# A change to a kernel

A Trainium2 kernel in raw Bass. Each change is traced through the code before it is run; then its result is given, and at the end why.

## The inputs

From the reference program:

~~~python
D_MODEL = 1024
BATCH = 1
SEQ = 1024
DEPTH = 1
DEC_BATCH = 8
DEC_SEQ = 8
PAST_LEN = 8192
PAGE_SIZE = 128
D_MIX = D_MODEL
W_A = D_MIX // 2
W_B = D_MIX - W_A
H_A = 8
H_B = 8
HD_B = W_B // H_B
D_IN = 2 * W_A + 2 * W_B
D_FF = 4 * D_MODEL
CONV_A_WIDTH = 31
CONV_B_WIDTH = 4
RG_C = 8.0
EPS = 1e-6
kernel_name = "hymba_conformer_rglru_adaln_decoder_step"
_drawn_inputs = setup_inputs
def setup_inputs(seed: int = 0) -> dict:
    key = jax.random.key(seed)
    ks = jax.random.split(key, 40)
    f32 = jnp.float32
    def nrm(k, shape, scale):
        return jax.random.normal(k, shape, f32) * scale
    u = jax.random.uniform(ks[0], (DEPTH, W_B), f32, 0.9, 0.999)
    a_base = u ** (1.0 / RG_C)
    lru_lambda = jnp.log(a_base) - jnp.log1p(-a_base)
    return {
        "x_prompt": nrm(ks[1], (BATCH, SEQ, D_MODEL), 1.0),
        "x_sample": nrm(ks[2], (DEC_BATCH, DEC_SEQ, D_MODEL), 1.0),
        "c_prompt": nrm(ks[3], (BATCH, D_MODEL), 1.0),
        "c_sample": nrm(ks[4], (DEC_BATCH, D_MODEL), 1.0),
        "state_conv_a": nrm(ks[5], (DEPTH, DEC_BATCH, CONV_A_WIDTH - 1, W_A), 1.0),
        "state_conv_b": nrm(ks[6], (DEPTH, DEC_BATCH, CONV_B_WIDTH - 1, W_B), 1.0),
        "state_lru_h": nrm(ks[7], (DEPTH, DEC_BATCH, W_B), 0.5),
        "w_ada": nrm(ks[8], (DEPTH, D_MODEL, 6 * D_MODEL), D_MODEL ** -0.5),
        "b_ada": nrm(ks[9], (DEPTH, 6 * D_MODEL), 0.02),
        "g_mix": 1.0 + nrm(ks[10], (DEPTH, D_MODEL), 0.02),
        "w_in": nrm(ks[11], (DEPTH, D_MODEL, D_IN), D_MODEL ** -0.5),
        "b_in": nrm(ks[12], (DEPTH, D_IN), 0.02),
        "conv_a_w": nrm(ks[13], (DEPTH, CONV_A_WIDTH, W_A), CONV_A_WIDTH ** -0.5),
        "conv_a_b": nrm(ks[14], (DEPTH, W_A), 0.02),
        "ln_a_g": 1.0 + nrm(ks[15], (DEPTH, W_A), 0.02),
        "ln_a_b": nrm(ks[16], (DEPTH, W_A), 0.02),
        "conv_b_w": nrm(ks[17], (DEPTH, CONV_B_WIDTH, W_B), CONV_B_WIDTH ** -0.5),
        "conv_b_b": nrm(ks[18], (DEPTH, W_B), 0.02),
        "w_gate_a": nrm(ks[19], (DEPTH, H_B, HD_B, HD_B), HD_B ** -0.5),
        "b_gate_a": nrm(ks[20], (DEPTH, W_B), 0.02),
        "w_gate_x": nrm(ks[21], (DEPTH, H_B, HD_B, HD_B), HD_B ** -0.5),
        "b_gate_x": nrm(ks[22], (DEPTH, W_B), 0.02),
        "lru_lambda": lru_lambda,
        "w_out": nrm(ks[23], (DEPTH, D_MIX, D_MODEL), D_MIX ** -0.5),
        "g_ffn": 1.0 + nrm(ks[24], (DEPTH, D_MODEL), 0.02),
        "w_up": nrm(ks[25], (DEPTH, D_MODEL, D_FF), D_MODEL ** -0.5),
        "w_down": nrm(ks[26], (DEPTH, D_FF, D_MODEL), D_FF ** -0.5),
        "g_final": 1.0 + nrm(ks[27], (D_MODEL,), 0.02),
    }
def setup_inputs(seed=0):
    import zlib
    import numpy as np
    out = dict(_drawn_inputs(seed))
    spreads = {}
    factors = {'g_mix': 2.956,
     'conv_a_b': 8.0,
     'ln_a_g': 22.406,
     'ln_a_b': 23.601,
     'b_gate_a': 8.0,
     'b_gate_x': 8.0,
     'g_ffn': 3.649,
     'g_final': 9.787}
    for name, (base, spread) in spreads.items():
        noise = np.random.default_rng([zlib.crc32(name.encode()), seed]).standard_normal(out[name].shape)
        drawn = base * np.exp(spread * noise) if base else spread * noise
        out[name] = __import__('jax').numpy.asarray(drawn.astype(out[name].dtype))
    for name, factor in factors.items():
        out[name] = (out[name] * factor).astype(out[name].dtype)
    return out
~~~

## The kernel

This version passes the check below. Parts that the changes do not touch are left out, as marked.

~~~python
from contextlib import ExitStack
import concourse.bass as bass
from concourse import mybir
F32 = mybir.dt.float32
F32R = mybir.dt.float32r
ALU = mybir.AluOpType
ACT = mybir.ActivationFunctionType
AX = mybir.AxisListType
P = 128
D = 1024
KD = D // P
SEQ = 1024
NB, TB = 8, 8
SMP = NB * TB
TOK = SEQ + SMP
NT = SEQ // P + 1
WA = 512
J = WA // P
KA, KB = 31, 4
# ... lines 20 to 22 left out
CH = 384
NC = 3
CW = [CH, CH, TOK - 2 * CH]
# ... lines 26 to 35 left out
C_BIN, C_BADA, C_GMIX, C_GFFN, C_CAB, C_LNG, C_LNB, C_CBB, C_BGA, C_BGX, C_LAM, C_CBW = (
    0, 16, 64, 72, 80, 84, 88, 92, 96, 100, 104, 108)
N_PAR = C_CBW + KB * J
M_SHM, M_SCM, M_GTM, M_SHF, M_SCF, M_GTF = (8 * i for i in range(6))
GW = 512
# ... lines 41 to 46 stand in the diff
def trunk(nc, x_prompt, x_sample, c_prompt, c_sample, state_conv_a, state_conv_b, state_lru_h,
          w_ada, b_ada, g_mix, w_in, b_in, conv_a_w, conv_a_b, ln_a_g, ln_a_b, conv_b_w, conv_b_b,
# ... lines 49 to 51 left out
    with ctx:
        def sb(name, shape, dt=F32):
            return ctx.enter_context(nc.sbuf_tensor(name, shape, dt))
        def shared(*layouts):
            out = {}
            for n, layout in enumerate(layouts):
                scope = ExitStack()
                for name, shape, dt in layout:
                    out[name] = scope.enter_context(nc.sbuf_tensor(name, shape, dt))
                if n < len(layouts) - 1:
                    scope.close()
                else:
                    ctx.push(scope)
            return out
        def sem(name):
            return ctx.enter_context(nc.semaphore(name))
        ident = sb("ident", [P, P])
        mean_w = sb("mean_w", [P, P])
        par = sb("par", [P, N_PAR])
        caw = sb("caw", [P, KA * J])
        mod = sb("mod", [P, 48, 9])
# ... lines 73 to 76 left out
        c_t = sb("c_t", [P, KD, 9])
# ... lines 78 to 81 left out
        sp = sb("sp", [P, 5, J])
        eps = sb("eps", [P, 1])
        ssq = sb("ssq", [P, 3, NT])
        h0_a = sb("h0_a", [P, NB])
        raw = sb("raw", [P, 2, D])
        tail_b = sb("tail_b", [P, J, NB * (KB - 1)])
        tail_bp = sb("tail_bp", [P, J, KB - 1])
# ... lines 89 to 97 stand in the diff
                    [("x2", [P, NT, D], F32)])
        conv_a, smp_prod, gel, x2 = rx["conv_a"], rx["smp_prod"], rx["gel"], rx["x2"]
        rh = shared([("ada0", [P, ADA0, KD, GW], F32)],
                    [("tmp_a", [P, KD, TOK], F32), ("tmp_b", [P, KD, TOK], F32)],
                    [("act_hi", [P, KD, TOK], F32R), ("act_lo", [P, KD, TOK], F32R)])
        ada0, act_hi, act_lo = rh["ada0"], rh["act_hi"], rh["act_lo"]
        tmp_a, tmp_b = rh["tmp_a"], rh["tmp_b"]
# ... lines 105 to 113 left out
        lru, ga, rec, sg, wb_hi, wb_lo = (rw[n] for n in ("lru", "ga", "rec", "sg", "wb_hi", "wb_lo"))
# ... lines 115 to 120 left out
        wg, rstd, gt_p, gt_s = rg["wg"], rg["rstd"], rg["gt_p"], rg["gt_s"]
        rt = shared([("sq", [P, J, CH], F32)], [("relu", [P, 2, CH], F32), ("relu2", [P, 2, CH], F32)],
                    [("stage", [P, 4, WA], F32)], [("raw_ada", [P, 2, 2 * GW], F32)], [("xn", [P, 2, D], F32)])
        raw_ada = rt["raw_ada"]
        sq, relu, relu2, stage, xn = rt["sq"], rt["relu"], rt["relu2"], rt["stage"], rt["xn"]
        ps = ctx.enter_context(nc.psum_tensor("ps", [P, 8, 512], F32))
        c_in, par_in, sa_in, wg_in = (sem(n) for n in ("c_in", "par_in", "sa_in", "wg_in"))
        x_in = [sem(f"x_in{t}") for t in range(NT)]
        ada0_in = [[sem(f"ada0_in{g}_{h}") for h in range(2)] for g in range(ADA0)]
# ... lines 130 to 135 stand in the diff
        act_ord, dve_ord = sem("act_ord"), sem("dve_ord")
        c_sig, c_silu, c_tr, c_cp = sem("c_sig"), sem("c_silu"), sem("c_tr"), sem("c_cp")
        par_tr, par_cp, sa_tr, sa_cp = sem("par_tr"), sem("par_cp"), sem("sa_tr"), sem("sa_cp")
        ada0_used, ada0_hi, ada0_lo, ada0_free = (sem(n) for n in ("ada0_used", "ada0_hi", "ada0_lo", "ada0_free"))
        ada_hi, ada_lo, ada_used = sem("ada_hi"), sem("ada_lo"), sem("ada_used")
        rows_out, ada_tr, ada_evac = sem("rows_out"), sem("ada_tr"), sem("ada_evac")
        c_zero = sem("c_zero")
        std_done, xn_done = sem("std_done"), sem("xn_done")
        tr_done, hf_d, hf_a = sem("tr_done"), sem("hf_d"), sem("hf_a")
        xt_done, mf_a, mf_d, mh_a, mh_d = (sem(n) for n in ("xt_done", "mf_a", "mf_d", "mh_a", "mh_d"))
        nhi_done, nlo_done = sem("nhi_done"), sem("nlo_done")
        nlo_even, nlo_odd = sem("nlo_even"), sem("nlo_odd")
        sc_done = sem("sc_done")
        hi_ready, lo_ready = sem("hi_ready"), sem("lo_ready")
        strip_a, strip_b = sem("strip_a"), sem("strip_b")
        evac_a, evac_b = sem("evac_a"), sem("evac_b")
        ga_ready, conva_tap, convb_tap = sem("ga_ready"), sem("conva_tap"), sem("convb_tap")
        smp_ready, smp_sum, smp_bias = sem("smp_ready"), sem("smp_sum"), sem("smp_bias")
        gated, tails = sem("gated"), sem("tails")
        st_tr, st_cp = sem("st_tr"), sem("st_cp")
# ... lines 156 to 159 left out
        mean_done, xc_done, sq_done, var_done, sd_done, xs_done, sig_done, ya_done = (
# ... lines 161 to 164 left out
        gt_mm, gt_cp = sem("gt_mm"), sem("gt_cp")
# ... lines 166 to 173 left out
        win_v = w_in[0].rearrange("(k p) n -> p k n", p=P)
        wada_v = w_ada[0].rearrange("(k p) n -> p k n", p=P)
# ... lines 176 to 180 left out
        rows = [P] * (NT - 1) + [SMP]
        a_t = [tmp_b[:, J + j, :] for j in range(J)]
# ... lines 183 to 189 stand in the diff
                eng.wait_ge(s, value)
        def wait_apart(eng, s, value):
            eng.wait_ge(pool_set, 1)
            eng.wait_ge(s, value)
# ... lines 194 to 204 left out
        def _(sp):
# ... lines 206 to 208 left out
            def load_piece(n_ge, slot, src, view):
                wait(sp, lo_ready, n_ge)
                dst = raw_k[:, slot, :, :] if view else raw[:, slot, :]
                sp.dma_start(dst, src).then_inc(raw_in[slot], 16)
            def load_ada(m, i):
                wait(sp, ada_lo, 4 * m + i - 1)
                sp.dma_start(raw_ada[:, i % 2, :].rearrange("p (k n) -> p k n", n=GW),
                             wada_v[:, 2 * i:2 * i + 2, bass.ds(m * GW + ADA0 * GW, GW)]).then_inc(ada_in[i % 2], 16)
            sp.wait_ge(c_in, 32)
            for g in range(ADA0):
                for h in range(2):
                    sp.dma_start(ada0[:, g, 4 * h:4 * h + 4, :],
                                 wada_v[:, 4 * h:4 * h + 4, g * GW:(g + 1) * GW]).then_inc(ada0_in[g][h], 16)
                if g == ADA0 - 1:
                    for s in range(2):
                        load_piece(0, s, win_v[:, :, s * WA:s * WA + P], True)
                for t in ((0,), (1, 2), (3,), (4, 5, 6, 7, 8))[g]:
# ... lines 226 to 250 stand in the diff
            sp.wait_ge(yal_done, NC)
            for t in range(NT):
                load_x(t)
            def down_piece(n, b, i, slot):
                load_piece(n - 1, slot, wdown_v[b * FI + i, :, :], False)
# ... lines 256 to 280 left out
        def _(pool):
# ... lines 282 to 293 left out
            def strip_lo(n, slot, used, count):
                wait(pool, used, count)
                lo(n, slot, w_lo[:, slot, :], w_hi[:, slot, :])
            def split_ada(q, slot):
                pool.wait_ge(ada_hi, q + 1)
                pool.tensor_tensor(aw_lo[:, slot, :], raw_ada[:, slot, :],
                                   aw_hi[:, slot, :].bitcast(F32), ALU.subtract).then_inc(ada_lo, 1)
# ... lines 301 to 307 left out
            def product(j):
                pool.wait_ge(evac_b, NC * (j + 1))
                pool.wait_ge(evac_a, NC * (j + 1))
                pool.tensor_tensor(ga[:, j, KA - 1:GA_P], ga[:, j, KA - 1:GA_P], sg[:, 0:SEQ],
                                   ALU.mult).then_inc(ga_ready, 1)
                pool.tensor_tensor(ga_s[:, j, :, KA - 1:GA_S], ga_s[:, j, :, KA - 1:GA_S],
                                   sg[:, SEQ:TOK].rearrange("p (b t) -> p b t", t=TB),
                                   ALU.mult).then_inc(ga_ready, 1)
            def sample_taps(j, slot):
                pool.wait_ge(ga_ready, 2 * j + 3)
                wait(pool, smp_sum, j - 1)
                for t in range(TB):
# ... lines 320 to 367 stand in the diff
            pool.wait_ge(convb_tap, 2 * KB * J)
            pool.wait_ge(var_done, NC)
            for j in range(J):
                w_out_lo(j)
                pool.wait_ge(a_done, j + 1)
# ... lines 373 to 386 stand in the diff
                pool.wait_ge(h_done, j + 1)
                pool.tensor_copy(h_end[:, j, 0:1], m_t[j][:, SEQ - 1:SEQ])
                pool.tensor_copy(h_end[:, j, 1:9],
# ... lines 390 to 395 stand in the diff
            def mlp(b, last):
                n = W_MLP0 + 2 + 8 * b
# ... lines 398 to 400 left out
                strip_lo(n + 2, 0, up_done, 12 * b + 3)
# ... lines 402 to 411 left out
        def _(act):
# ... lines 413 to 439 left out
            def norm(n, t, src, junk, wait_free):
# ... lines 441 to 443 left out
                act.activation(ssq[0:r, 1, t:t + 1], ssq[0:r, 0, t:t + 1], ACT.Sqrt, scale=1.0 / D,
                               bias=eps[0:r, :]).then_inc(std_done, 1)
            def modulate(n, t, scale, shift0, slot, lo_sem, free):
                hf = xn[:, slot, :].rearrange("p (k c) -> p k c", c=P)
                if t < NT - 1:
                    act.wait_ge(tr_done, n + 1)
                    wait(act, lo_sem, free)
                    for k in range(4, KD):
                        last = act.activation(hf[:, k, :], ps[:, bank_pair(n) + 1, (k - 4) * P:(k - 3) * P],
                                              ACT.Identity, scale=scale[:, k, 0:1],
                                              bias=mod[:, shift0 + k, 0:1])
# ... lines 455 to 464 left out
            def group_rows(g, bank):
                act.activation(ada_rows[:, :], ps[:, bank, :], ACT.Copy).then_inc(rows_out, 1)
            def group_out(g, bank, col):
                act.wait_ge(ada_tr, g + 1)
                for i in range(4):
                    last = act.activation(mod[:, bass.ds(4 * g + i, 1), :], ps[:, bank, col + 9 * i:col + 9 * i + 9].unsqueeze(1),
                                          ACT.Identity, bias=par[:, bass.ds(C_BADA + i + 4 * g, 1)])
                last.then_inc(ada_evac, 1)
            def ada_split(m, i):
                q, slot = 4 * m + i, i % 2
                wait_apart(act, ada_in[slot], 16 * (2 * m + i // 2 + 1))
                wait(act, ada_used, q - 1)
                act.activation(aw_hi[:, slot, :], raw_ada[:, slot, :],
                               ACT.Copy).then_inc(ada_hi, 1)
# ... lines 479 to 522 left out
            def unit_full(u):
# ... lines 524 to 526 left out
                act.activation(xu[:, u % 4, :], ps[:, bank, :], ACT.Identity, scale=sc_m[:, k, 0:1],
                               bias=mod[:, M_SHM + k, 0:1]).then_inc(mf_a, 1)
# ... lines 529 to 545 left out
            def chunk_out(c, src_bank, dst_p, dst_s, func, bias, done):
                if c < 2:
                    act.activation(dst_p(c * CH, CH), ps[:, src_bank, 0:CH], func, bias=bias).then_inc(done, 1)
                else:
                    act.activation(dst_p(c * CH, PROMPT2), ps[:, src_bank, 0:PROMPT2], func, bias=bias)
                    act.activation(dst_s, ps[:, src_bank, PROMPT2:PROMPT2 + SMP].rearrange("p (b t) -> p b t", t=TB),
                                   func, bias=bias).then_inc(done, 1)
            def value_out(c, bank, j):
                chunk_out(c, bank, lambda o, w: ga[:, j, KA - 1 + o:KA - 1 + o + w], ga_s[:, j, :, KA - 1:GA_S],
                          ACT.Identity, par[:, bass.ds(C_BIN + j, 1)], evac_a)
            def gate_out(c, bank, j):
                chunk_out(c, bank, lambda o, w: sg[:, o:o + w], sg[:, SEQ:TOK].rearrange("p (b t) -> p b t", t=TB),
                          ACT.Sigmoid, par[:, bass.ds(C_BIN + J + j, 1)], evac_b)
            def rec_out(c, bank, j, done):
                chunk_out(c, bank, lambda o, w: rec[:, j, KB - 1 + o:KB - 1 + o + w], rec_s[:, j, :, KB - 1:RB_S],
                          ACT.Identity, par[:, bass.ds(C_BIN + 2 * J + j, 1)], done)
            def gelu_out(c, bank, j, done):
# ... lines 563 to 598 stand in the diff
                act.wait_ge(strip_b, c + 1)
                gate_out(c, 2 * c + 1, 0)
# ... lines 601 to 621 stand in the diff
                        act.wait_ge(smp_sum, J)
                        for j in range(J):
                            out_s = conv_a[:, j, SEQ:TOK]
# ... lines 625 to 653 stand in the diff
                               scale=0.5, bias=hb[:, g, j:j + 1]).then_inc(done, 2)
                act.wait_ge(ready, NC * j + 3)
                act.activation(dst[:, 2 * CH:TOK], ps[:, bank + 2, 0:CW[2]], ACT.Tanh,
                               scale=0.5, bias=hb[:, g, j:j + 1]).then_inc(done, 1)
            def recurrence(j):
                gate_act(m_t[j], 0, gate_a, j, 0, evac_a)
                act.wait_ge(evac_a, NC * (2 * J + j + 1))
                act.activation(a_t[j], m_t[j], ACT.Exp, scale=k4[:, 1, j:j + 1], bias=k4[:, 1, j:j + 1]).then_inc(a_done, 1)
                act.wait_ge(a_done, j + 1)
                act.activation(m_t[j], m_t[j], ACT.Tanh, scale=k4[:, 0, j:j + 1], bias=k4[:, 0, j:j + 1]).then_inc(th_done, 1)
                gate_act(gx_t[j], 3, gate_x, j, 1, evac_b)
            def staged(n, dst, bank, r):
                act.wait_ge(st_tr, n + 1)
                act.activation(dst, ps[0:r, bank, :], ACT.Copy).then_inc(st_cp, 1)
                act.wait_ge(st_cp, n + 1)
            def w_out_hi(k):
# ... lines 670 to 701 stand in the diff
            def yb_hi(j):
                act.wait_ge(yb_done, j + 1)
# ... lines 704 to 706 left out
            def ya(c):
                t0, w, n = c * CH, CW[c], CW[c] if c < 2 else PROMPT2
# ... lines 709 to 730 left out
            w_out_hi(7)
            yb_hi(3)
            def gates_out(first, bank_p, bank_s):
                act.wait_ge(gt_mm, first + 1)
                act.activation(gt_p[:, :], ps[:, bank_p:bank_p + 2, :].rearrange("p a b -> p (a b)"), ACT.Copy).then_inc(gt_cp, 1)
# ... lines 736 to 742 stand in the diff
                n = NT + t
                if t == 1:
                    act.wait_ge(st_tr, 6)
                    act.activation(h_st[:, :], ps[0:9, 4, :], ACT.Copy).then_inc(st_cp, 1)
                    act.wait_ge(st_cp, 6)
                    act.dma_start(h_prompt[0], h_st[0:1, :]).then_inc(staged_out, 16)
                    act.dma_start(h_sample[0], h_st[1:9, :]).then_inc(staged_out, 16)
# ... lines 750 to 809 left out
        def _(dve):
# ... lines 811 to 995 left out
            def normalise(c):
                t0, w = c * CH, CW[c]
# ... lines 998 to 1030 left out
            def ya_lo(c):
                t0, w = c * CH, CW[c]
# ... lines 1033 to 1048 left out
            ya_lo(1)
            yb_lo(1)
# ... lines 1051 to 1057 stand in the diff
                if t < NT - 1:
                    dve.tensor_tensor(src, src, gt_p[:, :], ALU.mult).then_inc(gated, 1)
                    dve.wait_ge(gated, first + 1)
                    dve.tensor_tensor(x2[:, t, :], x2[:, t, :], src, ALU.add).then_inc(rmw_done, 1)
                else:
                    dve.tensor_tensor(src[0:SMP], src[0:SMP], gt_s[:, :], ALU.mult).then_inc(gated, 1)
                    dve.tensor_tensor(src[SMP:P], src[SMP:P], gt_s[:, :], ALU.mult).then_inc(gated, 1)
                    dve.wait_ge(gated, first + 2)
                    dve.tensor_tensor(x2[0:SMP, t, :], x2[0:SMP, t, :], src[0:SMP], ALU.add).then_inc(gated, 1)
                    dve.wait_ge(gated, first + 3)
                    dve.tensor_tensor(x2[0:SMP, t, :], x2[0:SMP, t, :], src[SMP:P], ALU.add).then_inc(rmw_done, 1)
            GATED = NT - 1 + 3
            dve.wait_ge(gt_cp, 2)
# ... lines 1071 to 1081 left out
            def squares(b):
                for q in range(12):
                    i, c = q // NC, q % NC
                    r, f = relu[:, q % 2, 0:CW[c]], relu2[:, q % 2, 0:CW[c]]
                    dve.wait_ge(up_evac, 12 * b + q + 1)
                    dve.tensor_tensor(f, r, r, ALU.mult).then_inc(r2_done, 1)
                    dve.wait_ge(r2_done, 12 * b + q + 1)
                    dve.wait_ge(ffhi_done, 12 * b + q + 1)
                    n = CH if c < 2 else PROMPT2
                    cols = slice(c * CH, c * CH + n)
                    ins = dve.tensor_tensor(wb_lo[:, FI + i, cols], f[:, 0:n], wb_hi[:, FI + i, cols].bitcast(F32),
                                            ALU.subtract)
                    if c == 2:
                        ins = dve.tensor_tensor(stk[:, i, SMP:P], f[:, PROMPT2:CW[c]], stk[:, i, 0:SMP].bitcast(F32),
                                                ALU.subtract)
                    ins.then_inc(fflo_done, 1)
# ... lines 1098 to 1121 left out
        def _(pe):
# ... lines 1123 to 1140 left out
            def group_turn(g, bank, col):
                pe.wait_ge(rows_out, g + 1)
                for i in range(4):
                    last = mm(ps[:, bank, col + 9 * i:col + 9 * i + 9], ada_rows[:, i * P:(i + 1) * P], pick[:, :],
                              start=True, stop=True)
                last.then_inc(ada_tr, 1)
# ... lines 1147 to 1183 left out
            def group_turn0(g):
                pe.wait_ge(rows_out, g + 1)
                for i in range(4):
                    at = P + 36 * g + 9 * i
# ... lines 1188 to 1231 left out
            def mean(c, bank, src, done):
                for j in range(J):
                    last = mm(ps[:, bank, 0:CW[c]], mean_w[:, :], src(j), start=(j == 0), stop=(j == J - 1))
                last.then_inc(done, 1)
            def mean_a(c):
                if c == 0:
                    pe.wait_ge(conva_tap, STEPS_A * J)
                    pe.wait_ge(smp_bias, J)
                mean(c, 2 + c, lambda j: conv_a[:, j, c * CH:c * CH + CW[c]], mean_done)
# ... lines 1241 to 1251 stand in the diff
                    for c in range(NC):
                        out, count = ((evac_b, NC * m - 1), (evac_b, NC * m), (evac_a, NC * m + 1),
# ... lines 1254 to 1265 stand in the diff
                pe.wait_ge(ada_hi, 4 * m + i + 1)
                pe.wait_ge(ada_lo, 4 * m + i + 1)
                ada(i, 6, aw_hi[:, i % 2, :], aw_lo[:, i % 2, :], ada_used)
            def first_step():
                for u in range(4, 14):
                    turn_unit(u)
                for c in range(NC):
                    pe.wait_ge(nlo_even, (4, 8, 9)[c])
                    pe.wait_ge(nlo_odd, (4, 8, 8)[c])
                    for s, done in ((0, strip_a), (1, strip_b)):
# ... lines 1276 to 1278 left out
                        strip(s, 2 * c + s, c, done)
                        if c == 0 and s == 0:
# ... lines 1281 to 1302 stand in the diff
            def recurrent_gates(j):
                pe.wait_ge(convb_tap, 2 * KB * (j + 1))
                for g, done, out in ((0, gate_a, evac_a), (1, gate_x, evac_b)):
                    for c in range(NC):
                        if j > 0:
# ... lines 1308 to 1327 stand in the diff
                    last = mm(ps[:, bank_p + k // 4, (k % 4) * P:(k % 4 + 1) * P], g[:, 0:1].broadcast_to([P, P]),
                              ident[:, :], start=True, stop=True)
                last.then_inc(gt_mm, 1)
                for k in range(KD):
                    last = mm(ps[0:SMP, bank_s + k // 4, (k % 4) * P:(k % 4 + 1) * P],
                              gt_tok[:, int(row0 == M_GTF), k, :], ident[:, :],
                              start=True, stop=True)
                last.then_inc(gt_mm, 1)
            pe.wait_ge(evac_a, 3 * J * NC)
# ... lines 1337 to 1343 stand in the diff
                    halves = [(ps[:, bank + h, :], wb_hi[:, k, h * 512:(h + 1) * 512],
                               wb_lo[:, slots[k], h * 512:(h + 1) * 512]) for h in range(2)]
# ... lines 1346 to 1361 left out
            for t in range(NT):
                wait(pe, rmw_done, t - 1)
                if t == 0:
                    pe.wait_ge(yhi_done, J)
                    pe.wait_ge(ylo_done, J)
# ... lines 1367 to 1378 stand in the diff
                        last.then_inc(st_tr, 1)
                    if t == 2:
                        pe.wait_ge(st_cp, 6)
                    turn(t - 1, t - 1, xn[:, 0, :])
            def mlp(b, first):
                n = W_MLP0 + 8 * b
                for i in range(FI):
                    at = (0, 1, 4, 7)[i]
                    pe.wait_ge(hi_ready, n + at + 1)
                    pe.wait_ge(lo_ready, n + at + 1)
                    if i == 1:
                        pe.wait_ge(rmw_done, NT * b + NT - 1)
                    for c in range(NC):
# ... lines 1392 to 1397 left out
                            pe.wait_ge(nlo_done, min(3 * c + 3, NT))
                        wait(pe, up_evac, 12 * b + 3 * i + c - 5)
# ... lines 1400 to 1405 stand in the diff
                    pe.wait_ge(rmw_done, NT * (b + 1) + max(t - 1, 0))
                    if t == 1:
# ... lines 1408 to 1444 left out
~~~

## The check

Each version is built for the chip and then run in the instruction-level simulator with its race detector on. The run must end, and the outputs must be finite and agree with the reference within bounds. A version can fail by a data race, a semaphore race, a deadlock, NaN or inf, wrong values, a read of memory that it has not written, or a refusal by the build. The simulator fills memory that was never written with NaN and refuses most reads of bytes that still belong to an earlier tile. The race detector takes semaphore waits and drains, with what follows from them, as order. Queue order serves between TensorE's matmuls and transposes, except in the row-tile case below; on another engine it does not order a compute instruction's write after an earlier compute instruction's read, whatever the distance. It also counts as data races, when nothing orders them, two engines on one PSUM bank and 32-partition quadrant, reads included; two matmuls from different row tiles of one tiling mode into one bank and quadrant; and two Pool instructions in which different Q7 cores both read or both write the same 16 partitions, the cores being counted from each operand's start partition. A wait on an engine's compute instruction covers its earlier compute instructions. Most reads of SBUF or PSUM bytes last written under another tensor's name are refused, padding included.

## Change 1, to the kernel above

~~~diff
--- before.py
+++ after.py
@@ -41,6 +41,9 @@
 ADA0 = 4
 ADA_G = 6 * D // GW
 ADA_PLAIN = 2
+ADA_S = 4
+LATE = ADA_G - ADA0 - ADA_S
+ROW_L = 4 * (ADA0 + ADA_S)
 C_LO = 32
 W_OUT0 = 16
 W_MLP0 = W_OUT0 + KD
@@ -89,9 +92,9 @@
         rr = shared([("tail_a", [P, J, NB * (KA - 1)], F32)],
                     [("gt_tok", [P, 2, KD, SMP], F32)])
         tail_a, gt_tok = rr["tail_a"], rr["gt_tok"]
-        rs = shared([("h_st", [9, WA], F32)], [("w_hi", [P, 2, D], F32R)])
-        h_st, w_hi = rs["h_st"], rs["w_hi"]
-        w_lo = sb("w_lo", [P, 2, D], F32R)
+        rs = shared([("h_st", [9, WA], F32)], [("ada_late", [P, 4, KD, P], F32)],
+                    [("w_hi", [P, 2, D], F32R), ("w_lo", [P, 2, D], F32R)])
+        h_st, ada_late, w_hi, w_lo = (rs[n] for n in ("h_st", "ada_late", "w_hi", "w_lo"))
         stk = sb("stk", [P, KD, P], F32R)
         rx = shared([("conv_a_below", [P, J, TOK], F32), ("smp_prod", [P, 2, SMP, KA], F32)],
                     [("conv_a", [P, J, TOK], F32), ("gel", [P, J, TOK], F32)],
@@ -130,6 +133,8 @@
         raw_in = [sem("raw_in0"), sem("raw_in1")]
         gf_in, stored = sem("gf_in"), sem("stored")
         ada_in = [sem("ada_in0"), sem("ada_in1")]
+        late_in = [sem(f"late_in{i}") for i in range(4)]
+        late_used, late_mod = sem("late_used"), sem("late_mod")
         staged_out = sem("staged_out")
         pool_set = sem("pool_set")
         pool_ord = sem("pool_ord")
@@ -183,7 +188,7 @@
         m_t = [tmp_a[:, J + j, :] for j in range(J)]
         a2_t = [tmp_b[:, j, :] for j in range(J)]
         gx_t = [tmp_a[:, j, :] for j in range(J)]
-        xsq = tmp_b[:, 0:J, :]
+        xsq = lru
         LO_SLOT = (2, 3, 4, 7, 5, 6, 0, 1)
         def wait(eng, s, value):
             if not isinstance(value, int) or value > 0:
@@ -226,25 +231,35 @@
                     load_x(t)
             sp.wait_ge(nlo_even, KD + 1)
             sp.wait_ge(nlo_odd, KD)
-            load_ada(0, 0)
-            load_ada(0, 1)
-            def step(m, nxt, apart=WA):
-                if nxt is not None:
+            for m in range(2 * J):
+                if m < 2 * J - 1:
+                    nxt, apart = ((m + 1) * P, WA) if m < J - 1 else (2 * WA + (m + 1 - J) * 2 * P, P)
                     for s in range(2):
-                        load_piece(2 * m + s + 1, s, win_v[:, :, bass.ds(nxt + s * apart, P)], True)
-                load_ada(m, 2)
-                load_ada(m, 3)
-                if nxt is not None:
-                    load_ada(m + 1, 0)
-                    load_ada(m + 1, 1)
-            with sp.Fori(0, J - 1) as j:
-                step(j, (j + 1) * P)
-            step(J - 1, 2 * WA, P)
-            with sp.Fori(0, J - 1) as j:
-                step(j + J, (j + 1) * (2 * P) + 2 * WA, P)
-            step(2 * J - 1, None)
-            for k in range(KD):
+                        load_piece(2 * m + s + 1, s, win_v[:, :, nxt + s * apart:nxt + s * apart + P], True)
+                if 0 < m <= ADA_S:
+                    load_ada(m - 1, 2)
+                    load_ada(m - 1, 3)
+                if m < ADA_S:
+                    load_ada(m, 0)
+                    load_ada(m, 1)
+            def load_late(a):
+                for i in range(4):
+                    wait(sp, late_used, 4 * (a - 1) + i + 1)
+                    at = (ADA0 + ADA_S + a) * GW + i * P
+                    sp.dma_start(ada_late[:, i, :, :], wada_v[:, :, at:at + P]).then_inc(late_in[i], 16)
+            def load_out(k):
                 load_piece(W_OUT0 + k - 1, k % 2, w_out[0, k * P:(k + 1) * P, :], False)
+            load_out(0)
+            load_out(1)
+            sp.wait_ge(strip_a, 2 * J * NC)
+            sp.wait_ge(strip_b, 2 * J * NC)
+            load_late(0)
+            for k in range(2, 6):
+                load_out(k)
+            for a in range(1, LATE):
+                load_late(a)
+            load_out(KD - 2)
+            load_out(KD - 1)
             sp.wait_ge(yhi_done, J)
             sp.wait_ge(ylo_done, J)
             sp.wait_ge(yah_done, NC)
@@ -320,48 +335,46 @@
                     last = pool.tensor_tensor(prod_v[:, slot, :, t, :], ga_s[:, j, :, t:t + KA],
                                               caw_j[:, bass.ds(j, 1), :].broadcast_to([P, NB, KA]), ALU.mult)
                 last.then_inc(smp_ready, 1)
-            def step(m, glu, last):
-                if not last:
+            def step(m):
+                if m < 2 * J - 1:
                     strip_lo(2 * m + 2, 0, strip_a, NC * (m + 1))
-                split_ada(4 * m + 2, 0)
-                split_ada(4 * m + 3, 1)
-                if not last:
+                if 0 < m <= ADA_S:
+                    split_ada(4 * m - 2, 0)
+                    split_ada(4 * m - 1, 1)
+                if m < 2 * J - 1:
                     strip_lo(2 * m + 3, 1, strip_b, NC * (m + 1))
-                    split_ada(4 * m + 4, 0)
-                if glu:
+                if m < ADA_S:
+                    split_ada(4 * m, 0)
+                if 0 < m < J:
                     product(m)
-                if not last:
-                    split_ada(4 * m + 5, 1)
-                if glu:
+                if m < ADA_S:
+                    split_ada(4 * m + 1, 1)
+                if 0 < m < J:
                     sample_taps(m, m % 2)
-            split_ada(0, 0)
-            split_ada(1, 1)
             product(0)
-            strip_lo(2, 0, strip_a, NC)
-            split_ada(2, 0)
-            strip_lo(3, 1, strip_b, NC)
-            split_ada(3, 1)
+            step(0)
             pool.wait_ge(sa_cp, 2)
             pool.wait_ge(xt_done, 2 * KD + 1)
             sample_taps(0, 0)
-            split_ada(4, 0)
-            split_ada(5, 1)
-            step(1, True, False)
-            with pool.Fori(2, J) as m:
-                step(m, True, False)
-            step(J, False, False)
+            for m in range(1, J + 1):
+                step(m)
             pool.wait_ge(ga_ready, 2 * J + 1)
             for j in range(J):
                 pool.tensor_copy(tail_a[:, j, :].rearrange("p (b s) -> p b s", b=NB), ga_s[:, j, :, TB:GA_S])
             pool.tensor_copy(tail_p[:, :, :], ga[:, :, SEQ:GA_P]).then_inc(tails, 1)
-            with pool.Fori(J + 1, 2 * J - 1) as m:
-                step(m, False, False)
+            for m in range(J + 1, 2 * J - 1):
+                step(m)
             pool.wait_ge(evac_a, (J + 2) * NC)
             pool.wait_ge(evac_b, (J + 2) * NC)
             for j in range(J):
                 pool.tensor_copy(tail_b[:, j, :].rearrange("p (b s) -> p b s", b=NB), rec_s[:, j, :, TB:RB_S])
             pool.tensor_copy(tail_bp[:, :, :], rec[:, :, SEQ:RB_P]).then_inc(tails, 1)
-            step(2 * J - 1, False, True)
+            pool.wait_ge(tails, 2)
+            def sample_gate(g, row0):
+                for k in range(KD):
+                    last = pool.tensor_copy(gt_tok[:, g, k, :].rearrange("p (b t) -> p b t", t=TB),
+                                            mod[:, row0 + k, 1:9].unsqueeze(2).broadcast_to([P, NB, TB]))
+                last.then_inc(tails, 1)
             def w_out_lo(k):
                 pool.wait_ge(lo_ready, W_OUT0 + k)
                 lo(W_OUT0 + k, k % 2, wb_lo[:, LO_SLOT[k], :], wb_hi[:, k, :])
@@ -373,14 +386,9 @@
                 pool.tensor_tensor(a2_t[j], a_t[j], a_t[j], ALU.mult).then_inc(a2_done, 1)
                 if j == 2:
                     pool.wait_ge(st_tr, 3)
-                    pool.wait_ge(ada_evac, ADA_G)
-                    for g, row0 in ((0, M_GTM), (1, M_GTF)):
-                        for k in range(KD):
-                            last = pool.tensor_copy(gt_tok[:, g, k, :].rearrange("p (b t) -> p b t", t=TB),
-                                                    mod[:, row0 + k, 1:9].unsqueeze(2).broadcast_to([P, NB, TB]))
-                    last.then_inc(tails, 1)
-                    pool.wait_ge(ada_tr, ADA_G)
-                    pool.wait_ge(st_tr, 1)
+                    pool.wait_ge(ada_tr, ADA0 + ADA_S)
+                    pool.wait_ge(ada_evac, ADA0 + ADA_S)
+                    sample_gate(0, M_GTM)
             pool.wait_ge(evac_a, 2 * J * NC)
             pool.wait_ge(evac_b, 2 * J * NC)
             for j in range(J):
@@ -390,6 +398,8 @@
                                  m_t[j][:, SEQ:TOK].rearrange("p (b t) -> p b t", t=TB)[:, :, TB - 1]).then_inc(hend_done, 1)
                 for k in ((), (4,), (5,), (6, 7))[j]:
                     w_out_lo(k)
+            pool.wait_ge(late_mod, 1)
+            sample_gate(1, M_GTF)
             pool.wait_ge(lo_ready, W_OUT0 + KD)
             lo(W_MLP0, 0, w_lo[:, 0, :], w_hi[:, 0, :])
             lo(W_MLP0 + 1, 1, w_lo[:, 1, :], w_hi[:, 1, :])
@@ -563,36 +573,37 @@
                 chunk_out(c, bank, lambda o, w: gel[:, j, o:o + w],
                           gel[:, j, SEQ:TOK].rearrange("p (b t) -> p b t", t=TB), ACT.Gelu_apprx_tanh,
                           par[:, bass.ds(C_BIN + 3 * J + j, 1)], done)
-            def step(m, first, last, out_a, out_b):
-                if not first:
-                    wait_apart(act, ada_used, 4 * m)
-                    group_rows(m + ADA0 - 1, 6)
+            def step(m, out_a, out_b):
+                turned = ADA0 + m - 2
+                if 2 <= m <= ADA_S + 1:
+                    act.wait_ge(ada_used, 4 * (m - 1))
+                    group_rows(turned, 6)
                 for c in range(NC):
-                    if c == 2 and not first:
-                        wait_apart(act, ada_tr, m + ADA0)
-                        group_out(m + ADA0 - 1, 7, 0)
-                    wait_apart(act, strip_a, NC * m + c + 1)
+                    if c == 2 and 2 <= m <= ADA_S + 1:
+                        group_out(turned, 7, 0)
+                    act.wait_ge(strip_a, NC * m + c + 1)
                     out_a(c, c % 2)
-                if not last:
+                if m < 2 * J - 1:
                     act.wait_ge(raw_in[0], 16 * (m + 2))
                     act.activation(w_hi[:, 0, :], raw[:, 0, :], ACT.Copy).then_inc(hi_ready, 1)
-                ada_split(m, 2)
-                ada_split(m, 3)
+                if m <= ADA_S:
+                    ada_split(m - 1, 2)
+                    ada_split(m - 1, 3)
                 for c in range(NC):
-                    wait_apart(act, strip_b, NC * m + c + 1)
+                    act.wait_ge(strip_b, NC * m + c + 1)
                     out_b(c, (c + 1) % 2)
-                if not last:
+                if m < 2 * J - 1:
                     act.wait_ge(raw_in[1], 16 * (m + 2))
                     act.activation(w_hi[:, 1, :], raw[:, 1, :], ACT.Copy).then_inc(hi_ready, 1)
-                if not last:
-                    ada_split(m + 1, 0)
-                    ada_split(m + 1, 1)
+                if m < ADA_S:
+                    ada_split(m, 0)
+                    ada_split(m, 1)
             def glu_step(j):
                 def out_b(c, bank):
                     if c == 0:
                         act.wait_ge(ga_ready, 2 * j + 1)
                     gate_out(c, bank, j)
-                step(j, False, False, lambda c, bank: value_out(c, bank, j), out_b)
+                step(j, lambda c, bank: value_out(c, bank, j), out_b)
             def first_out(c):
                 act.wait_ge(strip_a, c + 1)
                 value_out(c, 2 * c, 0)
@@ -601,21 +612,21 @@
             act.wait_ge(ga_ready, 1)
             first_out(0)
             first_out(1)
+            first_out(2)
             act.wait_ge(sa_tr, 2)
-            ada_split(0, 0)
-            ada_split(0, 1)
-            first_out(2)
             for s in range(2):
                 act.wait_ge(raw_in[s], 32)
                 act.activation(w_hi[:, s, :], raw[:, s, :], ACT.Copy).then_inc(hi_ready, 1)
-                if s == 0:
-                    ada_split(0, 2)
-                    ada_split(0, 3)
-            ada_split(1, 0)
-            ada_split(1, 1)
+            ada_split(0, 0)
+            ada_split(0, 1)
             def rec_step(q):
-                step(q + J, False, False, lambda c, bank: rec_out(c, bank, 2 * q, evac_a),
+                step(q + J, lambda c, bank: rec_out(c, bank, 2 * q, evac_a),
                      lambda c, bank: rec_out(c, bank, 2 * q + 1, evac_b))
+            def squares(c):
+                t0, w = c * CH, CW[c]
+                act.wait_ge(xc_done, c + 1)
+                act.wait_ge(ada_used, 4 * ADA_S)
+                act.activation(xsq[:, :, t0:t0 + w], conv_a[:, :, t0:t0 + w], ACT.Square).then_inc(sq_done, 1)
             def gelu_step(q, last):
                 def out_a(c, bank):
                     if q == 0 and c == 0:
@@ -625,29 +636,22 @@
                             act.activation(out_s, out_s, ACT.Identity,
                                            bias=par[:, C_CAB + j:C_CAB + j + 1]).then_inc(smp_bias, 1)
                     gelu_out(c, bank, 2 * q, evac_a)
-                step(q + J + J // 2, False, last, out_a,
-                     lambda c, bank: gelu_out(c, bank, 2 * q + 1, evac_b))
-            with act.Fori(1, J) as j:
+                def out_b(c, bank):
+                    if last and c == 2:
+                        squares(0)
+                    gelu_out(c, bank, 2 * q + 1, evac_b)
+                step(q + J + J // 2, out_a, out_b)
+            for j in range(1, J):
                 glu_step(j)
-            with act.Fori(0, J // 2) as q:
+            for q in range(J // 2):
                 rec_step(q)
             gelu_step(0, False)
             gelu_step(1, True)
-            act.wait_ge(ada_used, 4 * 2 * J)
-            group_rows(ADA_G - 1, 6)
-            act.wait_ge(ada_tr, ADA_G)
-            group_out(ADA_G - 1, 7, 0)
             act.wait_ge(k_done, 3 + 8)
-            act.wait_ge(strip_b, NC * 2 * J)
-            act.wait_ge(ada_used, 4 * 2 * J)
-            def squares(c):
-                t0, w = c * CH, CW[c]
-                act.wait_ge(xc_done, c + 1)
-                act.activation(xsq[:, :, t0:t0 + w], conv_a[:, :, t0:t0 + w], ACT.Square).then_inc(sq_done, 1)
             def deviation(c):
                 t0, w = c * CH, CW[c]
                 act.wait_ge(var_done, c + 1)
-                act.activation(rstd[:, t0:t0 + w], ps[:, 6 + c % 2, 0:w], ACT.Sqrt, bias=eps[:, :]).then_inc(sd_done, 1)
+                act.activation(rstd[:, t0:t0 + w], ps[:, 5 + c, 0:w], ACT.Sqrt, bias=eps[:, :]).then_inc(sd_done, 1)
             def gate_act(dst, bank, ready, j, g, done):
                 act.wait_ge(ready, NC * j + 2)
                 act.activation(dst[:, 0:2 * CH].rearrange("p (a b) -> p a b", b=CH), ps[:, bank:bank + 2, 0:CH], ACT.Tanh,
@@ -670,32 +674,30 @@
                 hi(W_OUT0 + k, k % 2, wb_hi[:, k, :], 16 * ((W_OUT0 + k) // 2 + 1))
             half_rows = 4 * (KA - 1)
             def staged_a(h):
-                staged(1 + h, stage[0:half_rows, h, :], 7 - h, half_rows)
+                staged(1 + h, stage[0:half_rows, h, :], 6, half_rows)
                 act.dma_start(ca_sample[0, 4 * h:4 * h + 4].rearrange("b s c -> (b s) c"),
                               stage[0:half_rows, h, :]).then_inc(staged_out, 16)
-            squares(0)
             squares(1)
             squares(2)
-            act.wait_ge(ada_lo, 4 * 2 * J)
-            w_out_hi(0)
             for c in range(NC):
                 deviation(c)
+            w_out_hi(0)
             w_out_hi(1)
+            recurrence(0)
             staged(0, stage[0:KA - 1, 2, :], 6, KA - 1)
             act.dma_start(ca_prompt[0, 0], stage[0:KA - 1, 2, :]).then_inc(staged_out, 16)
             staged_a(0)
-            recurrence(0)
+            recurrence(1)
             staged_a(1)
-            staged(3, stage[64:64 + KB - 1, 2, :], 7, KB - 1)
+            w_out_hi(2)
+            recurrence(2)
+            staged(3, stage[64:64 + KB - 1, 2, :], 6, KB - 1)
             act.dma_start(cb_prompt[0, 0], stage[64:64 + KB - 1, 2, :]).then_inc(staged_out, 16)
-            recurrence(1)
-            w_out_hi(2)
+            w_out_hi(3)
+            recurrence(3)
             staged(4, stage[32:32 + NB * (KB - 1), 2, :], 6, NB * (KB - 1))
             act.dma_start(cb_sample[0].rearrange("b s c -> (b s) c"),
                           stage[32:32 + NB * (KB - 1), 2, :]).then_inc(staged_out, 16)
-            recurrence(2)
-            w_out_hi(3)
-            recurrence(3)
             for j in range(J):
                 act.wait_ge(q_done, j + 1)
                 act.activation(m_t[j], m_t[j], ACT.Sqrt).then_inc(m_done, 1)
@@ -736,7 +738,7 @@
                 act.wait_ge(gt_mm, first + 2)
                 act.wait_ge(xs_done, NC)
                 act.activation(gt_s[:, :], ps[0:SMP, bank_s:bank_s + 2, :].rearrange("p a b -> p (a b)"), ACT.Copy).then_inc(gt_cp, 1)
-            gates_out(0, 4, 6)
+            gates_out(0, 4, 2)
             act.wait_ge(staged_out, 16 * 5)
             act.wait_ge(sc_done, 2)
             for t in range(NT):
@@ -1051,7 +1053,12 @@
             ya_lo(2)
             yb_lo(2)
             yb_lo(3)
-            dve.wait_ge(ada_evac, ADA_G)
+            dve.wait_ge(late_used, 4 * LATE)
+            b_late = par[:, C_BADA + ROW_L:C_BADA + 48].unsqueeze(2).broadcast_to([P, 48 - ROW_L, 9])
+            dve.tensor_tensor(mod[:, ROW_L:48, :], ps[:, 7, 0:9 * (48 - ROW_L)].rearrange("p (r c) -> p r c", c=9),
+                              b_late, ALU.add).then_inc(late_mod, 1)
+            dve.wait_ge(ada_evac, ADA0 + ADA_S)
+            dve.wait_ge(late_mod, 1)
             scales(sc_f, M_SCF, C_GFFN)
             def add_tile(t, bank, first):
                 src = ps[:, bank:bank + 2, :].rearrange("p a b -> p (a b)")
@@ -1241,11 +1248,9 @@
             def var_a(c):
                 pe.wait_ge(sq_done, c + 1)
                 if c == 1:
-                    pe.wait_ge(ada_evac, ADA_G)
-                if c == 2:
-                    pe.wait_ge(sd_done, 1)
-                mean(c, 6 + c % 2, lambda j: xsq[:, j, c * CH:c * CH + CW[c]], var_done)
-            def step(m, last=False, late=()):
+                    pe.wait_ge(ada_evac, ADA0 + ADA_S)
+                mean(c, 5 + c, lambda j: xsq[:, j, c * CH:c * CH + CW[c]], var_done)
+            def step(m, last=False):
                 for s, done in ((0, strip_a), (1, strip_b)):
                     pe.wait_ge(hi_ready, 2 * m + s + 1)
                     pe.wait_ge(lo_ready, 2 * m + s + 1)
@@ -1254,12 +1259,10 @@
                                       (evac_a, NC * m + 2), (evac_a, NC * m + 3), (evac_b, NC * m + 1))[3 * s + c]
                         wait(pe, out, count)
                         strip(s, (s + c) % 2, c, done)
-                        if c == 0 and s == 0:
-                            for i in late:
-                                ada_piece(m - 1, i)
-                            group_turn(m + ADA0 - 1, 7, 0)
-                        for i in ((), (2 * s,), (2 * s + 1,))[c]:
-                            ada_piece(m, i)
+                        if isinstance(m, int) and s == 0 and c == 0 and 2 <= m <= ADA_S + 1:
+                            group_turn(ADA0 + m - 2, 7, 0)
+                        if isinstance(m, int) and c > 0 and m <= ADA_S:
+                            ada_piece(m - 1, 2 * s + c - 1)
                         if last and 1 <= 3 * s + c <= NC:
                             mean_a(3 * s + c - 1)
             def ada_piece(m, i):
@@ -1281,22 +1284,18 @@
                             turn_unit(14)
                             turn_unit(15)
                             turn_samples()
-                ada_piece(0, 0)
-                ada_piece(0, 1)
                 pe.wait_ge(evac_a, NC)
             pe.wait_ge(par_cp, 4)
             pe.wait_ge(sa_cp, 2)
             pe.wait_ge(ada_evac, ADA0)
             first_step()
-            step(1, late=(2, 3))
-            with pe.Fori(2, 2 * J - 1) as m:
+            for m in range(1, 2 * J - 1):
                 step(m)
             step(2 * J - 1, True)
-            group_turn(ADA_G - 1, 7, 0)
             pe.wait_ge(wg_in, 64)
             pe.wait_ge(xc_done, NC)
             def turn_state(n, bank, r, src):
-                wait(pe, st_cp, n - 1)
+                wait(pe, st_cp, n)
                 for j in range(J):
                     last = nc.tensor.transpose(ps[0:r, bank, j * P:(j + 1) * P], src(j), ident[:, :])
                 last.then_inc(st_tr, 1)
@@ -1308,20 +1307,31 @@
                             pe.wait_ge(out, NC * (2 * J + j) - 2 + c)
                         mm(ps[:, 3 * g + c, 0:CW[c]], wg[:, g, j, :], cb[:, j, c * CH:c * CH + CW[c]],
                            start=True, stop=True).then_inc(done, 1)
+            def late_piece(a, i):
+                pe.wait_ge(late_in[i], 16 * (a + 1))
+                at = 36 * a + 9 * i
+                for k in range(KD):
+                    last = mm(ps[:, 7, at:at + 9], ada_late[:, i, k, :], c_t[:, k, :],
+                              start=(k == 0), stop=(k == KD - 1))
+                last.then_inc(late_used, 1)
             for c in range(NC):
                 var_a(c)
             pe.wait_ge(sd_done, NC)
             pe.wait_ge(tails, 1)
+            recurrent_gates(0)
             turn_state(0, 6, KA - 1, lambda j: tail_p[:, j, :])
-            turn_state(1, 7, 4 * (KA - 1), lambda j: tail_a[:, j, 0:120])
-            recurrent_gates(0)
+            turn_state(1, 6, 4 * (KA - 1), lambda j: tail_a[:, j, 0:120])
+            recurrent_gates(1)
+            late_piece(0, 0)
             turn_state(2, 6, 4 * (KA - 1), lambda j: tail_a[:, j, 120:240])
+            recurrent_gates(2)
+            late_piece(0, 1)
             pe.wait_ge(tails, 2)
-            turn_state(3, 7, KB - 1, lambda j: tail_bp[:, j, :])
-            recurrent_gates(1)
+            turn_state(3, 6, KB - 1, lambda j: tail_bp[:, j, :])
+            recurrent_gates(3)
             turn_state(4, 6, NB * (KB - 1), lambda j: tail_b[:, j, :])
-            recurrent_gates(2)
-            recurrent_gates(3)
+            for q in range(2, 4 * LATE):
+                late_piece(q // 4, q % 4)
             def gates(row0, bank_p, bank_s):
                 for k in range(KD):
                     g = mod[:, row0 + k, :]
@@ -1337,7 +1347,7 @@
             pe.wait_ge(evac_b, 3 * J * NC)
             pe.wait_ge(st_cp, 5)
             pe.wait_ge(tails, 3)
-            gates(M_GTM, 4, 6)
+            gates(M_GTM, 4, 2)
             def tile_product(t, bank, n_k, act_k, ready, slots):
                 for k in range(n_k):
                     ready(k)
@@ -1367,12 +1377,13 @@
                 if t % NC == 0 or t == NT - 1:
                     pe.wait_ge(yah_done, min(t // NC + 1, NC))
                     pe.wait_ge(yal_done, min(t // NC + 1, NC))
+                if t == 1:
+                    pe.wait_ge(gt_cp, 2)
                 tile_product(t, 0 if t % 2 == 0 else 2, KD,
                              lambda k: (act_hi[:, k, t * P:(t + 1) * P], act_lo[:, k, t * P:(t + 1) * P]),
                              w_out_ready if t == 0 else lambda k: None, LO_SLOT)
                 if t > 0:
                     if t == 1:
-                        pe.wait_ge(gt_cp, 2)
                         pe.wait_ge(hend_done, J)
                         for j in range(J):
                             last = nc.tensor.transpose(ps[0:9, 4, j * P:(j + 1) * P], h_end[:, j, :], ident[:, :])
@@ -1400,6 +1411,7 @@
                         strip(i % 2, up_bank(i, c), c, up_done)
                 if first:
                     pe.wait_ge(up_evac, 12)
+                    pe.wait_ge(tails, 4)
                     gates(M_GTF, 6, 4)
                     pe.wait_ge(gt_cp, 4)
                 for t in range(NT):
~~~

### Trace

1. Hunks in order.
 - Constants: `ADA_S = 4`, so `LATE` = 12-4-4 = 4 and `ROW_L` = 32.
 - `rs`: `h_st`, `ada_late` and `w_hi`+`w_lo` share bytes.
 - Semaphores: `late_in[4]`, `late_used`, `late_mod`. `xsq` moves from `tmp_b` to `lru`.
 - SP: unrolled steps, `load_late`, `load_out`.
 - Pool: unrolled steps, `tails` wait, `sample_gate` split in two.
 - ACT: unrolled steps, `squares(0)` inside the last gelu step, deviation banks 5+c, staging through bank 6, `gates_out(0, 4, 2)`.
 - DVE: `late_mod` add from bank 7.
 - PE: variance banks 5..7, `late_piece` in bank 7, gates on banks 4 and 2, `gt_cp` wait moved, `tails` 4 wait.

2. Space and names of `rs`. `ada_late` is 4*8*128*4 = 16384 bytes per partition. `w_hi` plus `w_lo` is 8192+8192 = 16384. The old total was 8192 shared plus 8192 alone, so nothing grows. The overlap makes three handovers to check.

3. Handover w to `ada_late`. SP waits `strip_a` 24 and `strip_b` 24 before `load_late(0)`. Those are the last strips from `w_hi`/`w_lo` (8 steps of 3). Pool's reads of `w_hi` precede those strips through `lo_ready`. Every byte of `ada_late[:, i]` is DMA-written before `pe.wait_ge(late_in[i], 16 * (a + 1))`. The handover is ordered.

4. Reload of `ada_late`. `wait(sp, late_used, 4 * (a - 1) + i + 1)`: a=1,i=0 needs 1; a=3,i=3 needs 12. Pieces increment in q order 0..15, so each slot is freed by exactly its own reader. Each `late_in[i]` has one DMA in flight, so the DMA page's warning about shared semaphores does not bite.

5. Handover `ada_late` to `h_st` and back to w. ACT writes `h_st` after `st_tr` 6, a PE transpose later in PE order than all pieces; that wait covers them. Pool writes `w_lo` after `late_mod` 1, which follows `late_used` 16. ACT's `w_hi` write for the MLP is in left-out lines; it already shared bytes with `h_st`, and ACT passes `gt_mm`, later than all pieces, in `gates_out(0, 4, 2)`. On the printed lines nothing is open.

6. Can SP, PE, Pool and ACT lock?
 - `load_out(0)`, `(1)` need `lo_ready` 15, 16, produced by Pool's step(6). Then `load_late(0)`.
 - `load_out(2..5)` need 17..20, that is `w_out_lo(0..3)`, the last of which needs `w_out_hi(3)` and Pool's j=2 waits.
 - `w_out_hi(3)` follows `staged(3)`, so PE must reach `turn_state(3)`. PE before that has only pieces (0,0) and (0,1), loaded by `load_late(0)`.
 - Pieces needing a=1 come after `turn_state(4)`, when `w_out_hi(3)` no longer depends on PE.
 - `load_out(6)` comes after `load_late(3)`, which needs `late_used` 12; once past `turn_state(4)`, PE supplies it without a further wait on ACT.

 No cycle.

7. Staging through bank 6 alone. `wait(pe, st_cp, n)`: n=1 needs `staged(0)`, which ACT does after `recurrence(0)`, for which PE has already issued `recurrent_gates(0)`. n=2 needs `staged(1)`, before `recurrence(1)`. n=3 needs `staged(2)`, before `recurrence(2)`. n=4 needs `staged(3)`, before `recurrence(3)`. Each is reached before the gates it would block; the counts agree.

8. Early steps. PE step(1) issues `ada_piece(0, 0..3)`; `ada_split(0,0)`,`(0,1)` precede it on ACT, `(0,2)`,`(0,3)` occur in ACT's step(1), with SP's loads at m=1 waiting `ada_lo` 1 and 2 from Pool's step(0). Pool's step(1) splits 2 and 3 right after `strip_lo(4)`, whose hi half ACT makes just before. At m=4 the splits are 14 and 15 and `ada_used` ends at 16. Group turns run m=2..5 for groups 4..7. The group turn at c=0 waits `rows_out` before piece c=1 overwrites bank 6. These close.

9. `squares(0)` before the last `gelu_out(2)`: does it hang? It waits `xc_done` 1; `mean_a(0)` is issued at s=0,c=1 of PE's step(7), and PE's s=1,c=2 strip needs only `evac_b` 22, given at c=0. `ada_used` 16 is long past. No hang from printed lines; the DVE side is left out. `tmp_b` shares bytes with the activations; `lru` avoids that. The layout of `rw` is left out, so what shared `lru`'s bytes is unseen; the `ada_used` wait points at the split buffers.

10. Removed waits. ACT's `strip_b` 24 still stands just before `out_b` at c=2, m=7, ahead of writes to `m_t`. The removed `ada_lo`/`ada_used` 32 waits also ordered Pool's `tail_b` copies of `rec` ahead of `w_out_hi(0)`. Does that matter? Pool's writes of `wb_lo` follow the new `pool.wait_ge(tails, 2)`. For ACT's `wb_hi[:, 0]` and `[:, 1]` it depends on whether they overlap `rec`, which is not printed. `ga` copies (tails 1) precede Pool's step(5), hence strips of step(7), which ACT waited on. The `rec` part remains a risk, not a finding.

11. PSUM banks. Variance uses 5, 6, 7; means use 2..4; bank 6's and bank 7's ada use ends by `ada_evac` 8, waited at c=1. PE waits `sd_done` 3 before gates on 0..5, staging on 6 and pieces on 7. In bank 7, each start clears the bits of the bank, not the data, as the Trainium skill's PSUM page says, and each group of eight finishes before the next begins, so the earlier columns survive. `gates(M_GTM, 4, 2)` comes after evac 36; `tile_product(1)` on banks 2 and 3 now waits `gt_cp` 2 first; t=0 uses 0 and 1.

12. DVE's bank 7 read waits `late_used` 16. Later PE writes to bank 7 in `turn` follow the normalisation of a tile added by DVE after this instruction. The operand is [128,16,9], one PSUM input and one SBUF broadcast, an allowed pair. Bias columns are 48..63, rows 32..47; weight columns (8+a)*512+i*128 give row 32+4a+i at column 9*(4a+i). Values match if `c_t` holds the activated c, set in left-out lines; its name and shape fit.

13. Gate copies. M_GTM rows 16..23 are groups 4 and 5, covered by `ada_evac` 8. `gt_tok` overwrites `tail_a` after `st_tr` 3. GTF rows follow `late_mod`, and PE waits `tails` 4. M_SHF rows 24..31 are group 6 and 7; ACT reads them after `sc_done` 2, which DVE gives after `ada_evac` 8. Closed.

14. Weighing: no printed line fails. The riskiest new access is `ada_late` over `w_hi`/`w_lo`, closed by `sp.wait_ge(strip_a, 2 * J * NC)` with its `strip_b` twin and by `pool.wait_ge(late_mod, 1)`. The residual risk is a race on unseen overlaps of `lru` or `wb_hi`. The forecast is that the version passes.

Verdict before the run: it passes the check (chance of passing: 77 in 100).

### Result

The version passed the check. It also gave the right result on a Trainium2 chip.

## Why change 1 passed

A near version failed with a data race:

~~~text
PsumBankConflict: PSUM bank conflict (core 0): PE WRITE(ps) and the earlier Activation READ(ps) both use PSUM bank 2, partitions 0-31, and nothing orders them: the earlier instruction is Activation instruction #289 and engine PE is only synchronized with Activation instructions through #287.
Prior Instruction I-1195 : ACT Activation wait:S[xs_done]>=3 out=[dt.float32@gt_s_set:[[1024, 64], [1, 1024]]] in=[dt.float32@ps_set+1024:[[4096, 64], [1, 1024]], 0, 1, 0] func=ActivationFunctionType.Copy  update:S[gt_cp]++1
[cut]
~~~

From that version to this one:

~~~diff
--- before.py
+++ after.py
@@ -1378,4 +1378,6 @@
                     pe.wait_ge(yah_done, min(t // NC + 1, NC))
                     pe.wait_ge(yal_done, min(t // NC + 1, NC))
+                if t == 1:
+                    pe.wait_ge(gt_cp, 2)
                 tile_product(t, 0 if t % 2 == 0 else 2, KD,
                              lambda k: (act_hi[:, k, t * P:(t + 1) * P], act_lo[:, k, t * P:(t + 1) * P]),
@@ -1383,5 +1385,4 @@
                 if t > 0:
                     if t == 1:
-                        pe.wait_ge(gt_cp, 2)
                         pe.wait_ge(hend_done, J)
                         for j in range(J):
~~~

The change moves the sample gate from banks 6 and 7 to banks 2 and 3: `gates_out(0, 4, 2)` on ACT and `gates(M_GTM, 4, 2)` on PE. `tile_product(t, 0 if t % 2 == 0 else 2, ...)` writes those same banks at t = 1. ACT still has to read them into `gt_s`, and without a wait that covers that copy PE can run ahead of it.

In this version `if t == 1: pe.wait_ge(gt_cp, 2)` stands before `tile_product`. `gt_cp` reaches 2 only with the `gt_s` copy's own increment, so PE's next write to bank 2 after the gate matmuls follows the read. At t = 0 banks 0 and 1 are used, which no gate copy reads.

The near version had the same wait inside `if t > 0`, after the product. Its message names PE writing bank 2 and the earlier ACT copy to `gt_s`, with `update:S[gt_cp]++1`, unordered. The message does not print the PE instruction, but the t = 1 product is the only PE work between the two places of the wait, so the write is that product.

The deciding rule is in the message, and the PSUM page agrees: PE and ACT must not touch one bank and quadrant at once, reads included. Another wait that the change adds, `pe.wait_ge(tails, 4)` ahead of `gates(M_GTF, 6, 4)`, also stands.

The trace in hindsight. The forecast was right. Step 11 decided it: "`tile_product(1)` on banks 2 and 3 now waits `gt_cp` 2 first", the very order that the near version lacked, since its wait stood after the product; the risk step 14 ranked highest was the `ada_late` overlap instead.



Steps 5, 9, 10 and 12 rested partly on left-out lines (the MLP's `w_hi` write, the `rw` layout, `rec` under `wb_hi`, `c_t`). The pass settles those doubts for the simulator; the chip run shows right values there, not every ordering.

To carry over. When a change moves a PSUM result to other banks, find the next matmul that writes those banks and check that the wait on the reading engine's copy stands before it, not after it in the same loop trip.
